# A change to a kernel

A Trainium2 kernel in raw Bass. Each change is traced through the code before it is run; then its result is given, and at the end why.

## The inputs

From the reference program:

~~~python
D_MODEL = 1024
BATCH = 1
SEQ = 256
DEPTH = 2
GRID_W = 64
CTX_LEN = 256
N_MIXERS = 2
N_HEADS = 16
HEAD_DIM = D_MODEL // N_HEADS
NA_KH = 8
NA_KW = 16
SWA_KV_HEADS = 4
SWA_GROUP = N_HEADS // SWA_KV_HEADS
SWA_WINDOW = 128
SWA_BLOCK = 128
D_FF = 4 * D_MODEL
ROPE_BASE = 10000.0
NORM_EPS = 1e-6
NEG_INF = -1e30
N_NA_LAYERS = (DEPTH + 1) // 2
N_SWA_LAYERS = DEPTH // 2
CHUNK = 64
Q_BLOCK = 128
N_A_LAYERS = DEPTH // 2
N_B_LAYERS = DEPTH - N_A_LAYERS
SSM_GROUP = 16
N_GROUPS = D_MODEL // SSM_GROUP
SSM_STATE = 64
HEAD_DIM_2 = 64
N_HEADS_2 = D_MODEL // HEAD_DIM_2
D_FF_2 = 2816
CONV_W = 3
EPS = 1e-6
DT_MIN = 1e-3
DT_MAX = 1e-1
_drawn_inputs = setup_inputs
def setup_inputs(seed=0):
    out = dict(first_inputs(seed))
    for name, value in second_inputs(seed + 1).items():
        if name != "x":
            out[name + "_2"] = value
    return out
def setup_inputs(seed=0):
    import zlib
    import numpy as np
    out = dict(_drawn_inputs(seed))
    spreads = {}
    factors = {'g_mix': 8.0,
     'g_mlp': 3.649,
     'na_q_gain': 8.0,
     'na_k_gain': 8.0,
     'na_rpb': 8.0,
     'swa_q_gain': 8.0,
     'swa_k_gain': 8.0,
     'swa_sink': 8.0,
     'a_norm_2': 7.7,
     'a_lam_re_2': 8.0,
     'a_b_re_2': 2.789,
     'a_b_im_2': 2.826,
     'a_c_re_2': 2.765,
     'a_c_im_2': 2.716,
     'kv_norm_2': 5.629,
     'k_norm_2': 8.0,
     'b_norm_2': 8.0,
     'b_q_norm_2': 8.0,
     'ffn_norm_2': 3.197,
     'ffn_conv_b_2': 4.74}
    for name, (base, spread) in spreads.items():
        noise = np.random.default_rng([zlib.crc32(name.encode()), seed]).standard_normal(out[name].shape)
        drawn = base * np.exp(spread * noise) if base else spread * noise
        out[name] = __import__('jax').numpy.asarray(drawn.astype(out[name].dtype))
    for name, factor in factors.items():
        out[name] = (out[name] * factor).astype(out[name].dtype)
    return out
~~~

## The kernel

This version passes the check below. Parts that the changes do not touch are left out, as marked.

~~~python
from contextlib import ExitStack, contextmanager
import numpy as np
import concourse.bass as bass
from concourse import mybir
ALU = mybir.AluOpType
ACT = mybir.ActivationFunctionType
AX = mybir.AxisListType
F32 = mybir.dt.float32
F32R = mybir.dt.float32r
P = 128
D = 1024
KT = D // P
SEQ = 256
TOK = 2 * SEQ
# ... lines 15 to 22 left out
VW = 256
RING = 4
# ... lines 25 to 78 left out
def make_plan():
    stages = [
        Stage("ada_first", "ADA", 0),
        Stage("qk0", "QK", 16, tok=TOK, ada=(0,) * 4 + (1,) * 12),
        Stage("v0", "V", 8, tok=TOK, ada=(1, 1, 1, 1, 1, 1, 1, 0)),
        Stage("wo0", "RES", 8, tok=TOK, ada=(1, 1, 1, 1, 1, 0, 0, 0), norm=True, gate=(0, 2)),
        Stage("up0a", "MLP", HALF, tok=TOK, ada=(0, 1, 1, 1) * 4),
        Stage("down0a", "RES", 8, units=2, tok=TOK, ada=(1,) * 16, gate=(0, 5)),
        Stage("up0b", "MLP", HALF, tok=TOK, ada=(1, 2, 2, 2) * 4),
        Stage("down0b", "RES", 8, units=2, tok=TOK, norm=True, gate=(0, 5)),
        Stage("q1", "QK", 8, plain=True),
        Stage("k1", "QK", 2, tok=TOK),
        Stage("v1", "V", 2, tok=TOK),
        Stage("wo1", "RES", 8, norm=True, gate=(1, 2)),
# ... lines 93 to 130 left out
for _name, _n in [("ones", P), ("block", P), ("pick", 8), ("ident", P), ("ntri", P), ("nones", P),
                  ("causal_neg", 384), ("window", 2 * TOK), ("cos", SEQ), ("sin", SEQ)]:
# ... lines 133 to 135 left out
N_CON = _at
def program(nc, weights, ada_w, ada_b, x_t, vecs, cons, bias_na, ssm_in, ssm_bc, scratch, out):
# ... lines 138 to 141 left out
    with ctx:
# ... lines 143 to 157 left out
        h = place("h", [P, KT, TOK])
# ... lines 159 to 161 left out
        u_hi = place("u_hi", [P, KT, TOK], F32R)
        u_lo = place("u_lo", [P, KT, TOK], F32R)
        con = place("con", [P, N_CON])
# ... lines 165 to 174 left out
        sq = place("sq", [P, 2, TOK])
        rs = place("rs", [P, 2, TOK])
        rsn_at = cursor[0]
        rsn = place("rsn", [P, TOK])
        ssum = place("ssum", [P, TOK])
        tmp = place("tmp", [P, 2, TOK])
# ... lines 181 to 183 left out
        hid_hi = place("hid_hi", [P, HALF, TOK], F32R, at=big)
        hid_lo = place("hid_lo", [P, HALF, TOK], F32R, at=big + 32768)
# ... lines 186 to 188 left out
        qk0 = place("qk0", [P, 16, TOK], at=big)
        val0 = place("val0", [P, 4, D], at=big + 32768)
        q1 = place("q1", [P, 8, SEQ], at=big)
        k1 = place("k1", [P, 2, TOK], at=big + 8192)
# ... lines 193 to 198 left out
        prob = place("prob", [P, 4, TOK], at=at_)
        prob_t = place("prob_t", [P, 4, TOK], at=at_ + 8192)
# ... lines 201 to 271 left out
        bank_pair = [ctx.enter_context(nc.psum_tensor(f"bank{i}", [P, 2, 512], F32)) for i in range(4)]
        psum = [bank_pair[i // 2][:, i % 2, :] for i in range(8)]
        TILE, SS, SS2, ADA_BANK = psum[0:4], psum[4], psum[5], psum[6]
        ROW_BANKS = (psum[5], psum[7])
        X_SQUARES = [sq[:, 0, :], sq[:, 1, :], rs[:, 0, :], rs[:, 1, :], tmp[:, 0, :], tmp[:, 1, :], sq[:, 1, :], ssum[:, :]]
        ADA_DUMP = bank_pair[3].rearrange("p a c -> p (a c)")
        def C(name, n=None):
            a, m = CON[name]
            return con[:, a:a + (n or m)]
# ... lines 281 to 289 left out
        S = {
            "hi": sem("unit_hi"),
            "lo": sem("unit_lo"),
            "unit": sem("unit_done"),
            "ada_read": sem("ada_read"),
            "mod": sem("mod_done"),
# ... lines 296 to 307 left out
        row_made, row_copied = sem("silu_row_made"), sem("silu_row_copied")
# ... lines 309 to 371 left out
        TABLES = {"down0b": [(n, p, 2 + 3 * n + (p + 1) // 2) for n in range(4) for p in range(4)],
# ... lines 373 to 378 left out
        def table_events(s, u):
            lag = 1 if s.tok == TOK else 2
# ... lines 381 to 400 left out
        NORM_TOK = {"mix0": TOK, "mlp0": TOK, "mix1": TOK}
        NORM_COLS = {n: slice(SEQ, TOK) for n in ("q2", "fup0", "fup1")}
# ... lines 403 to 407 left out
        NORM_AFTER = {"mlp0": "wo0", "mix1": "down0b", "mlp1": "wo1", "a": "down1b", "ffn0": "glu", "kv": "fdown0", "ffn1": "wo2"}
        NORM_BEFORE = {"qk0": 0, "up0a": 1, "q1": 2, "up1a": 3}
        HIDDEN = {"down0a": ("up0a", "d1"), "down0b": ("up0b", "d1"), "down1a": ("up1a", "d1"), "down1b": ("up1b", "d1"),
                  "fdown0": ("fup0", "f_lo"), "fdown1": ("fup1", "f_lo")}
        HANDOVER = {"v0": (("qk0", ("a1", "d1")),), "down0a": (("up0a", ("a1",)),), "up0b": (("down0a", ("d1",)),),
                    "down0b": (("up0b", ("a1",)),), "k1": (("q1", ("a1", "a3")),),
# ... lines 414 to 426 left out
        def out_bank(g):
            return psum[(6 if g < 32 else 2) + g // 2 % 2]
        MODS_NEEDED = {"mix0": 4, "mlp0": 10, "mix1": 16, "mlp1": 22}
        def value_bank(s, pair, b):
            if s.name == "v1":
                return TILE[2 + b]
            return psum[6 + pair % 2] if s.name == "v2" else TILE[pair % 2 * 2 + b]
        def tile_bank(s, jj):
            return (psum[0], psum[1], psum[4], psum[5])[jj] if s.name == "wo2" else TILE[(s.tile0 + jj) % RING]
        SB_EARLY = {2: 0, 4: 1, 6: 2}
        SB_SPLIT = (0, 2, 3, 4, 5)
# ... lines 438 to 459 left out
        for ctx_side in range(2):
            keys = TOK if ctx_side == 0 else SEQ
            for hp in range(KT):
                for qt in range(2):
                    at0 = ctx_side * SEQ + qt * P
                    heads = [(qk0[hb:hb + HD, hp, at0:at0 + P], qk0[hb:hb + HD, KT + hp, TOK - keys:TOK],
                              [val0[:, t, hp * P + hb:hp * P + hb + HD] for t in range((TOK - keys) // P, 4)])
                             for hb in (0, HD)]
                    ATT0.append((heads, keys, hp, ctx_side * SEQ, "ctx" if ctx_side else "na", qt))
        for hp in range(KT):
            for qt in range(2):
                heads = [(q1[hb:hb + HD, hp, qt * P:(qt + 1) * P], k1[hb:hb + HD, hp // 4, :],
                          [val1[:, t, (hp // 4) * P + hb:(hp // 4) * P + hb + HD] for t in range(4)]) for hb in (0, HD)]
                ATT1.append((heads, TOK, hp, 0, "swa", qt))
        @block.sync
        def _(sp):
            sp.dma_start(vec[:, :], vecs).then_inc(vec_in, 16)
            sp.dma_start(con[:, 0:N_EARLY], cons[:, 0:N_EARLY]).then_inc(early_in, 16)
# ... lines 478 to 503 left out
            for s in ST.values():
# ... lines 505 to 517 left out
                if s.name == "wo1":
# ... lines 519 to 534 left out
        def _(pe):
# ... lines 536 to 544 left out
            def ada_total(first=0):
                at = 8 * first
                pe.matmul(ADA_BANK[:, at:at + 8], ada_sb[:, :], C("pick"), start=True, stop=True).then_inc(ada_first_sum, 1)
            def silu_rows(c):
                pe.wait_ge(row_copied, c) if c else pe.wait_ge(silu_d, 1)
                for kt in range(KT):
                    mm = pe.matmul(ROW_BANKS[kt // 4][:, kt % 4 * P:(kt % 4 + 1) * P],
                                   silu_pad[:, kt, c:c + 1].to_broadcast([P, P]), C("ident"), start=True, stop=True,
# ... lines 553 to 557 left out
            for n in ("down0a", "down0b"):
# ... lines 559 to 563 left out
            SUM_BANKS = (SS, SS2)
            def table_turn(n, ri):
# ... lines 566 to 570 left out
                for t in range(QH):
                    mm = pe.transpose(SS2[:, t * P:(t + 1) * P], home(n)["ba"][:, t, ri, :, :].rearrange("p s h -> p (s h)"), C("ident"))
                mm.then_inc(pre_t, 1)
            def table_kernel(n):
# ... lines 575 to 578 left out
                for ri in range(2):
                    for t in range(QH):
                        for hf in range(2):
                            hs = slice(hf * 64, hf * 64 + 64)
                            mm = pe.matmul((SS2, ADA_BANK)[hf][32 * t:32 * t + SSM_H, P:2 * P], home(n)["bbar"][hs, ri, pair_slice(n).start + t, :],
# ... lines 584 to 607 left out
            def bank_left(s, bank):
                for name, released in HANDOVER[s.name]:
                    p = ST[name]
                    tiles = [t for t in range(p.tiles) if (p.tile0 + t) % RING == bank]
# ... lines 612 to 659 left out
            def gemm_tile(s, i, jj, body, rows=None):
# ... lines 661 to 668 left out
                for k in range(s.units):
# ... lines 670 to 673 left out
                    for t in range(here):
                        kt = k * KT + t
                        if jj == 0 and s.name not in KT_FIRST:
                            operand_ready(s, kt)
                        mm = products(s, jj, slot, t, kt, kt == 0, kt == total - 1)
                        if s.name in TABLES and t == 1:
                            table_mid(s, i * body * s.units + n)
                        if t == 5 and rows is not None:
                            row_total(rows)
                        if t in (2, 5) and len(sums) > t // 3:
                            sum_tile(*sums[t // 3])
                        if s.name == "q1" and i * body + jj == 4 and t == 2:
                            query_sums(0)
                        if s.name == "k1" and jj == 0 and t == 2:
                            query_sums(1)
                        if s.name == "k1" and jj == 0 and t == 5:
                            query_turn()
                    mm.then_inc(S["unit"], 1)
            def value_tile(s, i, jj, body):
                hi, lo = OPER[s.name]
                if jj % 2 == 0:
                    if isinstance(i, int) and i * body + jj < 4:
                        for b in range(s.tok // SEQ):
                            bank_left(s, 2 + b if s.name == "v1" else jj // 2 % 2 * 2 + b)
                    pe.wait_ge(S["a1"], value("a1", s, i * (body // 2) + (jj // 2 - 1)))
                slot = (s.unit0 + jj) % RING
                pe.wait_ge(S["lo"], i * body + (CREDIT + s.unit0 + jj + 1))
                for t in range(KT // 2):
                    kt = jj % 2 * (KT // 2) + t
                    first, final = kt == 0, kt == KT - 1
                    wh, wl = (w[:, slot, t * VW:(t + 1) * VW] for w in (w_hi, w_lo))
                    for tt in range(s.tok // P):
                        xs = slice(tt * P, (tt + 1) * P)
                        dst = value_bank(s, jj // 2, tt // 2)[:, tt % 2 * VW:(tt % 2 + 1) * VW]
                        pe.matmul(dst, hi[:, kt, xs], wh, start=first and tt % 2 == 0, stop=False, skip_group_check=True)
                        pe.matmul(dst, lo[:, kt, xs], wh, start=False, stop=False, skip_group_check=True)
                        mm = pe.matmul(dst, hi[:, kt, xs], wl, start=False, stop=final, skip_group_check=True)
                    if s.name == "v0" and i * body + jj == 7 and t < 2:
                        att_scores(ATT0, t, 0)
                    if s.name == "v1" and jj == 1 and t in (1, 2):
                        att_scores(ATT1, t - 1, 32)
                    if t == (0 if s.name == "v1" else 1):
                        for owed in sums_inside(s, i * body + jj):
                            sum_tile(*owed)
                        if s.name == "v2":
                            early_scores(i * body + jj)
                mm.then_inc(S["unit"], 1)
            def sum_tile(s, j):
                if s.name == "qk0" and j == 0:
                    pe.wait_ge(row_copied, 2)
                if s.name == "k2" and j == 0:
                    pe.wait_ge(n_v, LATE_NORM["kv"] + 1)
                pe.wait_ge(S["a1"], value("a1", s, j + 1))
                pe.wait_ge(S["a2"], value("a2", s, j - 1))
                b2 = (s.tile0 + j) % 2
                pe.matmul(SUM_BANKS[b2][:, 0:s.tok], C("block"), sq[:, b2, 0:s.tok], start=True, stop=True).then_inc(S["p2"], 1)
            def query_sums(b):
                if b == 0:
                    pe.wait_ge(pick_made, 1)
                pe.wait_ge(S["a1"], value("a1", ST["q1"], 4 * b + 4))
                for n in range(4):
                    mm = pe.matmul(psum[6][32 * n:32 * n + 32, 0:SEQ], silu_pad[:, b, :], sq[:, n // 2, n % 2 * SEQ:(n % 2 + 1) * SEQ],
                                   start=(b == 0), stop=(b == 1), skip_group_check=True)
                mm.then_inc(S["p2"], 4)
            def query_turn():
                pe.wait_ge(q_copied, 1)
                for qt in range(2):
                    mm = pe.transpose(psum[7][:, qt * P:(qt + 1) * P], q_cols[:, qt * P:(qt + 1) * P], C("ident"))
                mm.then_inc(q_turned, 1)
            def row_total(name):
                s = ST[name]
                squared, last = ("a3", s.tiles // 2 - 1) if s.kind == "GLU" else ("a1", s.tiles - 1)
                stage_end(pe, s, ("d3",))
                for n, part in enumerate((ssum[:, 0:s.tok], sq[:, last % 2, 0:s.tok])):
                    if n:
                        stage_end(pe, s, (squared,))
                    mm = pe.matmul(SS[:, 0:s.tok], C("ones"), part, start=(n == 0), stop=(n == 1))
                if name == "fdown0":
                    for t in range(2):
                        for n, part in enumerate((ssum[:, t * P:(t + 1) * P], sq[:, last % 2, t * P:(t + 1) * P])):
# ... lines 754 to 759 stand in the diff
                def leading():
                    first_tiles(s, body)
                    for jj in range(lead(s), body):
                        gemm_tile(s, 0, jj, body)
                def one(i, rows=None):
                    for jj in range(body):
                        gemm_tile(s, i, jj, body, rows=None if jj else rows)
                if name in KT_FIRST:
                    leading()
                    if s.kind == "QK":
                        for i in range(1, s.tiles // body):
                            one(i)
                    else:
                        with repeat(pe, s.tiles // body - 1) as i:
                            one(i + 1)
                elif name in LATE and name != "q2":
                    one(0, NORM_AFTER[LATE[name]])
                    with repeat(pe, s.tiles // body - 1) as i:
                        one(i + 1)
                elif name in HANDOVER and name not in TABLES and s.tiles > body:
                    one(0)
                    with repeat(pe, s.tiles // body - 1) as i:
                        one(i + 1)
                else:
                    for i in turns(pe, s, s.tiles // body):
                        one(i)
            def drained(name):
                stage_end(pe, ST[name], ("a1", "d1", "a2", "d2", "a3", "d3"))
            def evicted(name):
                stage_end(pe, ST[name], ("a1", "d1", "a3"))
            def copied(name):
                stage_end(pe, ST[name], ("a1",))
            def first_rows():
                for n in range(KT // 2):
                    pe.wait_ge(pair_made, n + 1)
                    pe.matmul(SS[:, :], C("ones"), X_SQUARES[2 * n], start=(n == 0), stop=(n == KT // 2 - 1)).then_inc(S["sq"], 1)
            def first_ada(n):
                pe.wait_ge(ada_first_in[n], 64)
                ada_body([ada_first[n][c][:, :] for c in range(4)], TILE[3])
            def first_total(n):
                pe.wait_ge(ada_first_copied, n + 1)
                if n:
                    pe.wait_ge(S["mod"], CREDIT + n)
                ada_total(n)
            pe.wait_ge(early_in, 16)
# ... lines 805 to 812 stand in the diff
                if g == 0:
                    stage_end(pe, ST["qk0"], ("a1", "d1", "a2", "d2"))
                    pe.wait_ge(S["a1"], value("a1", ST["v0"], 3))
                if base and m == 0:
                    stage_end(pe, ST["k1"], ("a1", "d1"))
                if base and m == 1:
                    pe.wait_ge(q_mean, 2)
                if base and m % 2 == 0:
                    pe.wait_ge(rope_d, 1 + (max(ROPE_PLACE[n] for n in (m // 2, 8)) if m < 8 else ROPE_PLACE[9]))
                if m >= 2:
                    pe.wait_ge(att_p, 2 * g - 2)
                for a in range(2):
                    q_ap, k_ap, _ = heads[a]
                    pe.matmul(psum[2 * score_pair(g) + a][:, 0:keys], q_ap, k_ap, start=True, stop=True).then_inc(att_s, 1)
            def att_transpose(groups, m, base):
                keys = groups[m][1]
                g = m + base
                if base and m == 0:
                    stage_end(pe, ST["k1"], ("a2",))
                if g == 0:
                    stage_end(pe, ST["v0"], ("a1",))
                for a in range(2):
                    pe.wait_ge(att_r, 2 * g + a + 1)
                    if g >= 1:
                        pe.wait_ge(att_e, 2 * g - 1 + a)
                    for t in range(keys // P):
                        mm = pe.transpose(psum[2 * turned_pair(g) + a][:, t * P:(t + 1) * P], prob[:, 2 * (g % 2) + a, t * P:(t + 1) * P], C("ident"))
                    mm.then_inc(att_t, 1)
            def att_values(groups, m, base):
                heads, keys, _, _, _, qt = groups[m]
                g = m + base
                pr = g // 2
                if g % 2 == 0 and pr >= 2:
                    pe.wait_ge(att_l, pr - 1)
                if g == 0:
                    pe.wait_ge(S["ada_read"], ST["wo0"].base["ada_read"])
                if base and m == 0:
                    stage_end(pe, ST["v1"], ("a1",))
                pe.wait_ge(att_e, 2 * g + 2)
                for t in range(keys // P):
                    for a in range(2):
                        mm = pe.matmul(out_bank(g)[a * HD:(a + 1) * HD, qt * P:(qt + 1) * P], heads[a][2][t],
                                       prob_t[:, 2 * (g % 2) + a, t * P:(t + 1) * P], start=(t == 0), stop=(t == keys // P - 1),
                                       skip_group_check=True)
                mm.then_inc(att_o, 1)
            def out_lead(name, kts):
                s = ST[name]
                done = 8 if name == "wo0" else 16
                for kt in kts:
                    pe.wait_ge(att_l, done + kt + 1)
                    for jj in range(2):
                        if kt == 0:
                            pe.wait_ge(S["lo"], CREDIT + s.unit0 + jj + 1)
                        mm = products(s, jj, (s.unit0 + jj) % RING, kt, kt, kt == 0, kt == KT - 1)
                        if kt == KT - 1:
                            mm.then_inc(S["unit"], 1)
            def out_product(name):
                s = ST[name]
                out_lead(name, range(3, KT))
                stage_end(pe, ST["v" + name[-1]], ("a1",))
                for jj in (2, 3):
                    gemm_tile(s, 0, jj, 4)
                for jj in range(4):
                    gemm_tile(s, 1, jj, 4)
            def attention(groups, base, following):
                n_g = len(groups)
                for n in range(1, n_g + 2):
                    if n + 1 < n_g:
                        att_scores(groups, n + 1, base)
                    if 0 <= n - 1 < n_g:
                        att_transpose(groups, n - 1, base)
                    if 0 <= n - 2 < n_g:
                        att_values(groups, n - 2, base)
                    if n == n_g - 1:
                        pe.wait_ge(att_p, 2 * (base + n_g) - 2)
                        out_lead(following, (0,))
                    elif n == n_g:
                        out_lead(following, (1, 2))
            gemm("qk0")
            pe.wait_ge(late_in, 16)
# ... lines 893 to 909 stand in the diff
            pe.wait_ge(pre_ta, 2 * PIECES)
            pe.wait_ge(pre_ka, PIECES)
            def ssm_turn_u(k):
                pe.wait_ge(S["d1"], value("d1", ST["win"], 4 * k + 4))
                for half in range(2):
                    for t in range(4):
                        mm = pe.transpose(psum[4 + 2 * k + half][:, t * P:(t + 1) * P],
                                          u_sc[:, k, 4 * half + t, :, :].rearrange("p k c -> p (k c)"), C("ident"))
                    mm.then_inc(ssm_tu, 1)
            def ssm_groups(k):
                pe.wait_ge(ssm_ua, k + 1)
                pe.wait_ge(ssm_ud, k + 1)
                for half in range(2):
                    for t in range(4):
                        mm = pe.transpose(psum[4 + 2 * k + half][:, t * P:(t + 1) * P],
                                          u_t[:, k, 4 * half + t, :, :].rearrange("p s h -> p (s h)"), C("ident"))
                    mm.then_inc(ssm_tg, 1)
            def ssm_states(q):
                pe.wait_ge(ssm_ga, q // 2 + 1)
                pe.wait_ge(ssm_gd, q // 2 + 1)
                pe.wait_ge(bat_in[q], 16)
                for jj in range(QJ):
                    for hf in range(2):
                        kt, gl = divmod((q * QJ + jj) * 2 + hf, 8)
                        for ri in range(2):
                            at = (jj * 2 + ri) * NCH
                            mm = pe.matmul(psum[q][hf * 64:hf * 64 + 64, at:at + NCH],
                                           BAT_TAB[q][:, jj, ri, hf * 64:hf * 64 + 64], u_g[:, kt // 4, gl, kt % 4, :],
                                           start=True, stop=True, skip_group_check=True)
                mm.then_inc(ssm_x, 1)
            def ssm_sites(k, a):
                for k4 in range(4):
                    for hf in range(2):
                        gl = 2 * a + hf
                        yield (2 * k + k4 // 2, k4, k4 % 2 * 8 + gl, hf * 64,
                               psum[4 + 2 * k + hf][k4 * NCH:(k4 + 1) * NCH, a * P:(a + 1) * P])
            def ssm_local(k):
                for q in (2 * k, 2 * k + 1):
                    pe.wait_ge(tab_in[q], 32)
                for a in range(4):
                    for q, k4, g, hb, dst in ssm_sites(k, a):
                        pe.matmul(dst, u_g[:, k, g % 8, k4, :], TOEP_TAB[q][:, g, :], start=(a == 0), stop=False,
                                  skip_group_check=True)
            def ssm_carried(k):
                for q in (2 * k, 2 * k + 1):
                    pe.wait_ge(ssm_h, q + 1)
                for a in range(4):
                    for ri in range(2):
                        for q, k4, g, hb, dst in ssm_sites(k, a):
                            mm = pe.matmul(dst, H_ST[q][hb:hb + 64, ri, g // 2, :], CA_TAB[q][hb:hb + 64, g // 2, ri, :],
                                           start=False, stop=(ri == 1), skip_group_check=True)
                mm.then_inc(ssm_y, 1)
            def ssm_turn_y(k):
                pe.wait_ge(ssm_ya, (2, 3)[k])
                pe.wait_ge(ssm_yd, k)
                for half in range(2):
                    for t in range(4):
                        mm = pe.transpose(psum[2 * k + half][:, t * P:(t + 1) * P],
                                          y_t[:, k, 4 * half + t, :, :].rearrange("p g h -> p (g h)"), C("ident"))
                    mm.then_inc(ssm_ty, 1)
            for k in range(2):
                ssm_turn_u(k)
            for k in range(2):
                ssm_groups(k)
            for q in range(NQ):
                ssm_states(q)
            ssm_local(0)
            ssm_carried(0)
            ssm_local(1)
            ssm_turn_y(0)
            ssm_carried(1)
            ssm_turn_y(1)
            gemm("glu")
            gemm("fup0"); gemm("fdown0")
            def sb_scores(p):
                if p == 0:
                    pe.wait_ge(sb_m, 1)
                    drained("k2")
                    stage_end(pe, ST["q2"], ("a1", "a3", "dv"))
                if p < 3:
# ... lines 990 to 995 left out
                for keys, cols, qs in ((slice(0, P), slice(0, SEQ), slice(0, SEQ)), (slice(P, SEQ), slice(SEQ, 384), slice(P, SEQ))):
                    for a in range(2):
                        hs = slice(a * HD, (a + 1) * HD)
                        mm = pe.matmul(bank_pair[p % 3][:, a, cols], k2[hs, p, keys], q2[hs, p, qs], start=False, stop=False,
                                       skip_group_check=True)
                mm.then_inc(sb_s, 1)
            def sb_sums(p):
                pe.wait_ge(sb_d2, p + 1)
                for a in range(2):
                    pe.matmul(bank_pair[p % 3][:, a, P:SEQ], C("nones"), sb_r[:, p % 3, a, SEQ:384], start=False, stop=False,
                              skip_group_check=True)
                cols = slice(SEQ, 384) if p in SB_SPLIT else slice(0, 384)
                for a in range(2):
                    mm = pe.matmul(bank_pair[p % 3][:, a, cols], C("ntri"), sb_r[:, p % 3, a, cols], start=False, stop=True,
# ... lines 1010 to 1017 left out
            def sb_values(p):
# ... lines 1019 to 1023 left out
                for t, cols, ws in ((0, slice(0, SEQ), slice(0, SEQ)), (1, slice(P, SEQ), slice(SEQ, 384))):
                    for a in range(2):
                        n = 2 * p + a
                        mm = pe.matmul(psum[6 + p % 2][a * HD:(a + 1) * HD, cols], val2[:, t, n * HD:(n + 1) * HD],
# ... lines 1028 to 1062 left out
        def _(act):
# ... lines 1064 to 1079 left out
            def tile(s, i, jj, body, first=False):
                j = i * body + jj
                bank = TILE[(s.tile0 + jj) % RING]
                n_done = i * (body * s.units) + (CREDIT + s.unit0 + (jj + 1) * s.units)
                b2 = (s.tile0 + jj) % 2
                if s.kind == "QK":
# ... lines 1086 to 1091 left out
                    if s.more.get("plain"):
                        if j >= 4:
                            act.wait_ge(S["p2"], value("p2", s, 4))
                        A(sq[:, j % 4 // 2, j % 2 * SEQ:(j % 2 + 1) * SEQ], bank[:, 0:s.tok], ACT.Square).then_inc(S["a1"], 1)
                        A(q1[:, j, :], bank[:, 0:s.tok], ACT.Copy, scale=VC(QK_GAIN[s.name][0], j)).then_inc(S["a3"], 1)
                        return
                    act.wait_ge(S["p2"], value("p2", s, j - 1))
                    A(sq[:, b2, 0:s.tok], bank[:, 0:s.tok], ACT.Square).then_inc(S["a1"], 1)
                    if s.name in LATE:
                        A(QK_DST[s.name][:, bass.ds(j, 1), 0:s.tok].rearrange("p a t -> p (a t)"), bank[:, 0:s.tok],
# ... lines 1102 to 1109 left out
                elif s.kind == "V":
# ... lines 1111 to 1115 left out
                    if jj % 2:
                        act.wait_ge(S["unit"], n_done)
                        cols = bass.ds(i * (body // 2 * VW) + jj // 2 * VW, VW)
                        for b in range(s.tok // SEQ):
                            src = value_bank(s, jj // 2, b)[:, :].rearrange("p (t c) -> p t c", c=VW)
                            if s.name == "v2":
                                for t in range(2):
                                    last = A(val2[:, t, cols], src[:, t, :], ACT.Copy, scale=col_y[:, 2 * t:2 * t + 1])
                            else:
                                last = A(VAL[s.name][:, 2 * b:2 * b + 2, cols], src, ACT.Copy)
# ... lines 1126 to 1134 left out
                elif s.kind == "MLP":
# ... lines 1136 to 1138 left out
                    chain.link(A(rs[:, b2, 0:s.tok], bank[:, 0:s.tok], ACT.Relu))
# ... lines 1140 to 1150 left out
                elif s.kind == "GLU" and jj % 2:
# ... lines 1152 to 1154 left out
                    A(rs[:, pb, 0:SEQ], bank[:, 0:SEQ], ACT.Sigmoid).then_inc(S["a2"], 1)
# ... lines 1156 to 1179 left out
            def query_copy():
                act.wait_ge(S["p2"], value("p2", ST["q1"], 8))
                A(q_cols[:, :], psum[6][:, 0:SEQ], ACT.Copy).then_inc(q_copied, 1)
# ... lines 1183 to 1201 left out
            def qk_root(s, i, jj, body):
# ... lines 1203 to 1207 left out
                chain.link(A(v, (SS, SS2)[b2][:, 0:s.tok], ACT.Identity, bias=half_eps[:, :], scale=-0.5 * INV_HD))
# ... lines 1209 to 1252 left out
            def first_copy(n):
# ... lines 1254 to 1256 left out
                A(ada_sb[:, :], TILE[3][:, 0:P], ACT.Copy).then_inc(ada_first_copied, 1)
# ... lines 1258 to 1296 left out
            def table_turned(n, ri):
                act.wait_ge(pre_out[ri], 16 * n)
                act.wait_ge(pre_t, 2 * n + ri + 1)
                A(home(n)["bat"][:, ri, :, :].rearrange("p j c -> p (j c)"), SS2[:, :], ACT.Copy).then_inc(pre_ta, 1)
            def table_kernel(n):
                act.wait_ge(pre_kout, 16 * CH * n)
                act.wait_ge(pre_k, n + 1)
                for t in range(QH):
                    for hf in range(2):
                        last = A(home(n)["kern"][:, 2 * t + hf, :], (SS2, ADA_BANK)[hf][32 * t:32 * t + SSM_H, P:2 * P], ACT.Copy)
# ... lines 1307 to 1345 left out
            def att_exp(groups, m, base):
# ... lines 1347 to 1349 left out
                for a in range(2):
# ... lines 1351 to 1356 left out
                    A(prob[:, 2 * (g % 2) + a, 0:keys], psum[2 * score_pair(g) + a][:, 0:keys], ACT.Exp, bias=stat[:, 0, b, a:a + 1],
                      scale=-1.0 if kind == "swa" else 1.0, accum_out=stat[:, 1, b, a:a + 1]).then_inc(att_p, 1)
            def att_out_hi(groups, m, base):
                _, _, hp, at0, _, qt = groups[m]
# ... lines 1361 to 1377 left out
            stage("wo0"); norm(1, "mlp0")
            stage("up0a"); stage("down0a"); stage("up0b"); stage("down0b")
# ... lines 1380 to 1382 left out
            stage("wo1"); norm(3, "mlp1")
# ... lines 1384 to 1386 left out
            for k in range(2):
                act.wait_ge(ssm_tu, 2 * k + 1)
                A(u_t[:, k, :, 0:4, :].rearrange("p g s h -> p s g h"),
                  psum[4 + 2 * k][:, :].rearrange("p (s g h) -> p s g h", s=4, g=8), ACT.Copy).then_inc(ssm_ua, 1)
            for k in range(2):
                act.wait_ge(ssm_tg, 2 * k + 1)
                A(u_g[:, k, 0:4, :, :].rearrange("p g k c -> p (g k c)"), psum[4 + 2 * k][:, :], ACT.Copy).then_inc(ssm_ga, 1)
# ... lines 1394 to 1398 left out
            def y_copy(k, hf):
                A(y_t[:, k, :, hf:8:2, :].rearrange("p t a h -> p a t h"),
                  psum[4 + 2 * k + hf][:, :].rearrange("p (a t h) -> p a t h", a=4, t=CH), ACT.Copy).then_inc(ssm_ya, 1)
# ... lines 1402 to 1435 left out
            A(mask_r[:, :], C("causal_neg"), ACT.Copy)
            A(ntri_r[:, :], C("ntri"), ACT.Copy)
            A(ident_r[:, :], C("ident"), ACT.Copy).then_inc(sb_m, 1)
# ... lines 1439 to 1450 left out
            def sb_softplus(p):
# ... lines 1452 to 1455 left out
                A(sb_e[:, p % 2], sb_e[:, p % 2], ACT.Ln, bias=C("ones")[:, 0:1]).then_inc(sb_a1, 1)
            def sb_out_hi(p):
                act.wait_ge(sb_o, p + 1)
                A(u_hi[:, p, 0:SEQ], psum[6 + p % 2][:, 0:SEQ], ACT.Copy).then_inc(sb_h, 1)
# ... lines 1460 to 1481 left out
        def _(dve):
# ... lines 1483 to 1511 left out
            def dcol(t, j, cols):
                return t[:, bass.ds(j, 1), cols].rearrange("p a t -> p (a t)")
            def tile(s, i, jj, body, first=False):
                j = i * body + jj
                bank = tile_bank(s, jj)
# ... lines 1517 to 1526 left out
                elif s.kind == "IN":
                    dve.wait_ge(S["unit"], n_done)
                    TT(u_sc[:, i, :, jj, :], bank[:, 0:SEQ].rearrange("p (c s) -> p s c", s=CH),
# ... lines 1530 to 1532 left out
                elif s.kind == "QK":
# ... lines 1534 to 1540 left out
                    if s.name == "k1":
                        dve.wait_ge(S["a1"], value("a1", s, j + 1))
                        dve.tensor_copy(dcol(QK_DST[s.name], j, all_), bank[:, all_]).then_inc(S["d1"], 1)
# ... lines 1544 to 1551 left out
                elif s.kind == "RES":
                    dve.wait_ge(S["unit"], n_done)
                    gate = s.more.get("gate")
                    if gate is None:
                        part = bank
                        if s.name in HIDDEN:
                            part = tmp[:, b2, :]
                            link(TT(part[:, all_], bank[:, all_], rsn[:, all_], ALU.mult))
                        TT(dcol(h, j, all_), part[:, all_], dcol(h, j, all_), ALU.add).then_inc(S["d1"], 1)
                    else:
                        for hf in range(s.tok // SEQ):
                            cs = slice(hf * SEQ, (hf + 1) * SEQ)
                            last = STT(dcol(h, j, cs), bank[:, cs], mod[:, gate[0], bass.ds(j + gate[1] * 8, 1), hf],
# ... lines 1565 to 1583 left out
                elif s.kind == "GLU" and jj % 2:
                    pb, pair = jj // 2, i * 2 + jj // 2
                    val = TILE[(s.tile0 + jj - 1) % RING]
# ... lines 1587 to 1593 left out
            def residual(s, i, jj, body):
                j = i * body + jj
                bank = tile_bank(s, jj)
                dve.wait_ge(S["unit"], i * body + (CREDIT + s.unit0 + jj + 1))
                gate = s.more.get("gate")
                if gate is None:
                    last = TT(dcol(h, j, slice(0, s.tok)), bank[:, 0:s.tok], dcol(h, j, slice(0, s.tok)), ALU.add)
                else:
                    for hf in range(s.tok // SEQ):
                        cs = slice(hf * SEQ, (hf + 1) * SEQ)
                        last = STT(dcol(h, j, cs), bank[:, cs], mod[:, gate[0], bass.ds(j + gate[1] * 8, 1), hf],
# ... lines 1605 to 1621 left out
            def late_mean(s, j):
# ... lines 1623 to 1625 left out
                STT(tmp[:, b2, 0:s.tok], (SS, SS2)[b2][:, 0:s.tok], -0.5 * INV_HD, rsn[:, 0:s.tok], ALU.mult,
# ... lines 1627 to 1655 left out
            def gate_scaled(s, pair, pb):
                dve.wait_ge(S["unit"], pair * 2 + (CREDIT + s.unit0 + 2))
                dve.wait_ge(S["conv"], value("conv", s, pair - 1))
                TT(f_g[:, pb, :], TILE[(s.tile0 + 2 * pb + 1) % RING][:, 0:SEQ], rsn[:, 0:SEQ], ALU.mult).then_inc(S["g1"], 1)
            def gate_conv(s, pair, pb):
                layer = int(s.name[-1])
                val, gate = TILE[(s.tile0 + 2 * pb) % RING], f_g[:, pb, :]
# ... lines 1663 to 1678 left out
            def query_picks():
                dve.wait_ge(row_made, 2)
                link(dve.tensor_copy(silu_pad[:, 0, 0:2], C("block")[:, HD - 1:HD + 1]))
                link(dve.memset(silu_pad[:, 1, 0:2], 0.0))
                dve.tensor_copy(silu_pad[:, 1, 2:4], C("block")[:, HD - 1:HD + 1]).then_inc(pick_made, 1)
            def query_mean():
                dve.wait_ge(q_turned, 1)
                for qt in range(2):
                    sums = psum[7][:, qt * P:(qt + 1) * P].rearrange("p (g r) -> p g r", r=32)[:, :, 0:4]
# ... lines 1688 to 1697 left out
            def rope(tiles):
                for m in tiles:
# ... lines 1700 to 1706 left out
                    link(TT(rope_sin[:, n % 2, :], turned[:, m, :], C("sin"), ALU.mult))
                    link(TT(dst, dst, C("cos"), ALU.mult))
                    TT(dst, dst, rope_sin[:, n % 2, :], ALU.add).then_inc(rope_d, 1)
            def qk_scale(s, i, jj, body):
# ... lines 1711 to 1719 left out
                else:
                    bank = TILE[(s.tile0 + jj) % RING]
                    STT(dst, bank[:, 0:s.tok], VC(QK_GAIN[s.name][0], j + QK_GAIN[s.name][1]), y, ALU.mult, ALU.mult).then_inc(S["d1"], 1)
# ... lines 1723 to 1725 left out
            def stage(name):
# ... lines 1727 to 1815 left out
                else:
                    for i in turns(dve, s, s.tiles // body, chain, n_links, (*WITH_ADA, *TABLES, *WHOLE, "wo1", "wo2", "glu", "fdown0")):
# ... lines 1818 to 1963 left out
            newton(0, TOK)
# ... lines 1965 to 2001 left out
            def att_max(groups, m, base):
                _, keys, hp, _, kind, qt = groups[m]
# ... lines 2004 to 2010 left out
                if kind == "swa":
                    window = C("window")[:, qt * TOK:(qt + 1) * TOK]
# ... lines 2013 to 2020 left out
            def att_scale(groups, m, base):
                _, keys, _, _, kind, _ = groups[m]
# ... lines 2023 to 2031 left out
            def att_out_lo(groups, m, base):
                _, _, hp, at0, _, qt = groups[m]
# ... lines 2034 to 2062 left out
            stage("wo0"); norm(1, "mlp0")
            stage("up0a"); stage("down0a"); stage("up0b"); stage("down0b")
# ... lines 2065 to 2069 left out
            stage("wo1"); norm(3, "mlp1")
            stage("up1a"); stage("down1a"); stage("up1b"); stage("down1b")
            stage("win")
            for k in range(2):
                dve.wait_ge(ssm_tu, 2 * k + 2)
                dve.tensor_copy(u_t[:, k, :, 4:8, :].rearrange("p g s h -> p s g h"),
                                psum[5 + 2 * k][:, :].rearrange("p (s g h) -> p s g h", s=4, g=8)).then_inc(ssm_ud, 1)
            for k in range(2):
                dve.wait_ge(ssm_tg, 2 * k + 2)
                dve.tensor_copy(u_g[:, k, 4:8, :, :].rearrange("p g k c -> p (g k c)"), psum[5 + 2 * k][:, :]).then_inc(ssm_gd, 1)
# ... lines 2080 to 2083 left out
            for q in range(NQ):
# ... lines 2085 to 2087 left out
                xs = psum[q][:, :].rearrange("p (j r c) -> p r j c", j=QJ, r=2)
# ... lines 2089 to 2104 left out
            def gelu_y(m):
# ... lines 2106 to 2108 left out
                TT(y2[:, m], psum[2 * k + half][:, :].rearrange("p (s k c) -> p s k c", s=4, k=4),
# ... lines 2110 to 2125 left out
            dve.tensor_copy(y_t[:, 1, :, 1:8:2, :].rearrange("p t a h -> p a t h"),
                            psum[7][:, :].rearrange("p (a t h) -> p a t h", a=4, t=CH)).then_inc(ssm_yd, 1)
# ... lines 2128 to 2150 left out
            def sb_out_lo(p):
                dve.wait_ge(sb_h, p + 1)
                TT(u_lo[:, p, 0:SEQ], psum[6 + p % 2][:, 0:SEQ], u_hi[:, p, 0:SEQ].bitcast(F32), ALU.subtract).then_inc(sb_l, 1)
# ... lines 2154 to 2173 left out
        def _(pool):
# ... lines 2175 to 2219 left out
            pool.dma_start(con[:, N_EARLY:], cons[:, N_EARLY:]).then_inc(late_in, 16)
# ... lines 2221 to 2261 left out
            for n, tiles in enumerate(TURNS):
                made, name = ("a3", "q1") if n < 4 else ("d2", "k1")
                pool.wait_ge(S[made], value(made, ST[name], tiles[-1] % 8 + 1))
                if n == 0:
                    stage_end(pool, ST["down0b"], ("d1",))
# ... lines 2267 to 2273 left out
            stage_end(pool, ST["wo1"], ("unit",))
# ... lines 2275 to 2314 left out
def shape_constants():
# ... lines 2316 to 2321 left out
    put("ones", np.ones((P, P)))
    put("block", (i[:, None] // HD == i[None, :] // HD))
    put("ntri", np.where(i[:, None] >= i[None, :], -1.0, 0.0))
    put("nones", -np.ones((P, P)))
    diag = (i[None, :] > i[:, None])
    causal = np.concatenate([diag, np.ones((P, P), bool), diag], axis=1)
# ... lines 2328 to 2341 left out
def kernel(**inputs):
# ... lines 2343 to 2373 left out
    x_t = np.concatenate([a["x"][0], a["ctx"][0]]).T.reshape(KT, P, TOK).transpose(1, 0, 2)
# ... lines 2375 to 2410 left out
~~~

## The check

Each version is built for the chip and then run in the instruction-level simulator with its race detector on. The run must end, and the outputs must be finite and agree with the reference within bounds. A version can fail by a data race, a semaphore race, a deadlock, NaN or inf, wrong values, a read of memory that it has not written, or a refusal by the build. The simulator fills memory that was never written with NaN and refuses most reads of bytes that still belong to an earlier tile. The race detector takes semaphore waits and drains, with what follows from them, as order. Queue order serves between TensorE's matmuls and transposes, except in the row-tile case below; on another engine it does not order a compute instruction's write after an earlier compute instruction's read, whatever the distance. It also counts as data races, when nothing orders them, two engines on one PSUM bank and 32-partition quadrant, reads included; two matmuls from different row tiles of one tiling mode into one bank and quadrant; and two Pool instructions in which different Q7 cores both read or both write the same 16 partitions, the cores being counted from each operand's start partition. A wait on an engine's compute instruction covers its earlier compute instructions. Most reads of SBUF or PSUM bytes last written under another tensor's name are refused, padding included.

## Change 1, to the kernel above

~~~diff
--- before.py
+++ after.py
@@ -754,6 +754,9 @@
                             mm = pe.matmul(SS[:, SEQ + 2 * t:SEQ + 2 * t + 2], part, C("ones")[:, 0:2],
                                            start=(n == 0), stop=(n == 1), skip_group_check=True)
                 mm.then_inc(S["sq"], 1)
+            def keep_clock(n, cols, bank):
+                for _ in range(n):
+                    pe.matmul(bank[:, 0:cols], C("ones"), con[:, 0:cols], start=True, stop=True)
             def gemm(name):
                 s = ST[name]
                 body = min(4, s.tiles)
@@ -805,8 +808,10 @@
             for c in range(2):
                 silu_rows(c)
             first_rows()
+            keep_clock(2, SEQ, TILE[0])
             first_ada(0)
             first_total(0)
+            keep_clock(3, SEQ, TILE[0])
             def att_scores(groups, m, base):
                 heads, keys = groups[m][:2]
                 g = m + base
@@ -893,17 +898,17 @@
             gemm("v0")
             attention(ATT0, 0, "wo0")
             out_product("wo0")
-            row_total("wo0"); drained("wo0")
+            row_total("wo0"); drained("wo0"); keep_clock(6, TOK, psum[7])
             gemm("up0a"); gemm("down0a")
             gemm("up0b"); gemm("down0b")
-            row_total("down0b"); drained("down0b")
+            row_total("down0b"); drained("down0b"); keep_clock(5, TOK, psum[7])
             gemm("q1")
             pe.wait_ge(late_in, 16)
             gemm("k1")
             gemm("v1")
             attention(ATT1, 32, "wo1")
             out_product("wo1")
-            row_total("wo1"); drained("wo1")
+            row_total("wo1"); drained("wo1"); keep_clock(3, TOK, psum[7])
             gemm("up1a"); gemm("down1a")
             gemm("up1b"); gemm("down1b")
             gemm("win")
~~~

### Trace

1. The hunks in order.
 - Hunk 1 adds `keep_clock(n, cols, bank)`: n matmuls with stationary `C("ones")` and moving `con[:, 0:cols]`, into `bank[:, 0:cols]`. No semaphore is touched.
 - Hunk 2 adds 2 such matmuls on `TILE[0]` (psum[0]) with 256 columns after `first_rows()`, and 3 after `first_total(0)`.
 - Hunk 3 adds 6, 5 and 3 matmuls of 512 columns on psum[7] after the drains of wo0, down0b and wo1.

2. Operand legality. `con` is placed as `[P, N_CON]` with the default dtype, and `C("ones")` is 128 of its columns, so both operands share a dtype. The output is 128 partitions by 256 or 512 fp32, at most 2048 bytes: one bank, the limit the Trainium skill's PSUM page sets for one matmul. Each matmul opens and closes its own group. The array is used whole, so no row tile differs.

3. Are the bytes of `con` loaded? In list order ones is 0:128, block 128:256, pick 256:264, ident 264:392 and ntri 392:520. The first calls read 0:256. PE waits `early_in` before them, and `ada_total` reads `C("pick")` at 256:264 long before `late_in`, so `N_EARLY` passes 256. The 512-column calls reach into ntri, perhaps in the late DMA. PE runs `pe.wait_ge(late_in, 16)` after `gemm("qk0")`, ahead of v0 and so ahead of all three calls. The read is closed on either side of `N_EARLY`.

4. psum[0] at the start. PE's printed earlier writes are `silu_rows` (psum[5], psum[7]), `first_rows` (SS, psum[4]), `first_ada` (TILE[3]) and `ada_total` (psum[6]). Could another engine be in psum[0]? The printed ACT copy reads TILE[3]; no printed access before qk0 touches bank 0. The next PE writer is qk0 tile 0, with start true at kt 0. Its readers wait for units raised by later PE instructions, and PSUM writes land in PE issue order, so the filler is finished before a reader.

5. psum[7] after wo0. It held attention outputs for g < 32 (`psum[6 + g//2 % 2]`), and `ADA_DUMP` covers banks 6 and 7. Attention first: `out_lead` waits `att_l` up to 16 for wo0, where 16 hp outputs exist over two context sides. That covers the evictions.

6. Can an ADA dump of wo0 still be writing bank 7? The dump lines are left out. The plan gives wo0 `ada=(1, 1, 1, 1, 1, 0, 0, 0)`: five units, the last at tile 4. `drained("wo0")` waits a1 and d1 of all eight tiles as well as the others. Whether ACT or DVE does the dump, that engine's tile-7 increment follows it, and a wait on an instruction covers earlier ones. GpSimd cannot reach PSUM. This direction is ordered by the printed plan.

7. Could up0a's first dump overtake the six matmuls? Its plan is `(0, 1, 1, 1) * 4`, so tile 0 carries no dump. Tile 0's eviction needs an up0a unit, issued by PE after the filler. A dump at tile 1 on the same engine comes after that. The exact placement is unseen, but the zero entry orders it on the printed plan.

8. psum[7] after down0b. up0b's last two ADA units belong to tile 15; down0b lists none, and its own a1/d1 waits come later on both engines. Table work printed in that stage uses SS2 and ADA_BANK, banks 5 and 6. Afterwards `query_sums` writes psum[6], and `query_turn` writes psum[7] from the same PE queue; the DVE read waits `q_turned`, hence after the five fillers. The open group of `query_sums` sits in another bank, so start=True here clears no bits of it.

9. psum[7] after wo1. ATT1 outputs go to psum[2] or psum[3], while scores and transposes may use bank 7 (the pair functions are left out). Their readers are ACT and DVE work; wo1's last evictions follow on those engines and `drained("wo1")` waits for them. wo1 has no ADA units. The next printed users of bank 7 are `ssm_turn_u` transposes, whose DVE reader waits `ssm_tu`.

10. Counts and deadlock. No wait value uses a count of plain matmuls, and `S["sq"]` is still incremented by `row_total` before the filler. The added work waits for nothing, so it cannot block; no result bank is left holding filler that is later read, since the later PE writes cover what their readers take.

11. Weighing. The riskiest access is the 512-column write to psum[7] after wo0 beside `ADA_DUMP`; the last dump at tile 4, followed by `drained("wo0")` and up0a's leading 0, closes it. What remains is an unprinted user of bank 7 or bank 0. The forecast is a pass.

Verdict before the run: it passes the check (chance of passing: 84 in 100).

### Result

The version passed the check. It also gave the right result on a Trainium2 chip.

## Why change 1 passed

A near version failed with a data race:

~~~text
PsumBankConflict: PSUM bank conflict (core 0): PE WRITE(bank2) and the earlier Activation READ(bank2) both use PSUM bank 5, partitions 0-31, and nothing orders them: the earlier instruction is Activation instruction #23 and engine PE is only synchronized with Activation instructions through #21.
Prior Instruction I-10841 : ACT Activation wait:S[silu_row_made]>=2 out=[dt.float32@silu_row_53_set+1024:[[2048, 128], [1, 512]]] in=[dt.float32@bank2_set+512:[[1024, 128], [1, 512]], 0, 1, 0] func=ActivationFunctionType.Copy 
[cut]
~~~

From that version to this one:

~~~diff
--- before.py
+++ after.py
@@ -809,8 +809,8 @@
                 silu_rows(c)
             first_rows()
-            keep_clock(2, SEQ, SS2)
+            keep_clock(2, SEQ, TILE[0])
             first_ada(0)
             first_total(0)
-            keep_clock(3, SEQ, SS2)
+            keep_clock(3, SEQ, TILE[0])
             def att_scores(groups, m, base):
                 heads, keys = groups[m][:2]
~~~

The easiest place to race is the filler right after `first_total(0)`, because `silu_rows` has written `ROW_BANKS = (psum[5], psum[7])` and Activation may still be copying the second row out. `silu_rows(1)` waits `row_copied` at 1, which covers the first row's copies only. Nothing printed between it and either of the first two `keep_clock` calls waits for 2.

The near version put both fillers in `SS2`, which is psum[5]. Its message names a PE write to bank 5 against an Activation read waiting `silu_row_made` >= 2, instruction #23, with PE synchronized only through #21, which PE learns in `first_total(0)`.

Here the calls read `keep_clock(2, SEQ, TILE[0])` and `keep_clock(3, SEQ, TILE[0])`. TILE[0] is psum[0], outside `ROW_BANKS`, and no printed access reads it before qk0. `first_rows()` writes only SS, psum[4], which is not a row bank; before qk0's sum tiles write SS and SS2, `sum_tile` runs `pe.wait_ge(row_copied, 2)`.

The deciding rule comes from the message and the skill's PSUM page: two engines on one bank and quadrant need an order, reads included. The psum[7] fillers stand behind `drained(...)`, whose waits reach later instructions of the evicting engines.

The trace in hindsight. The forecast was right. Step 4 decided it: it lists `silu_rows` on psum[5] and psum[7] and finds no printed access to psum[0] before qk0. It does not name the copies still pending in the row banks, the race the near version met. Recounted: ones to ntri fill 0:520, `ADA_DUMP` spans banks 6 and 7, wo0 has five units, ATT1 outputs lie in psum[2] and psum[3]. Steps 5 to 9 rest on left-out lines: the attention pair functions, `stage_end`, the dump and the evictions. The pass settles the doubt over an unprinted user of bank 0 or bank 7 in the simulator; the chip run gave the right result.

To carry over. When filler matmuls are added to keep TensorE busy, list for the chosen PSUM bank every other engine's read or write that may still be pending at that point and find the wait that covers it, since matmul queue order covers only TensorE's own accesses.
